# A change to a kernel

A Trainium2 kernel in Tile. Each change is traced through the code before it is run; then its result is given, and at the end why.

## The inputs

From the reference program:

~~~python
D_MODEL = 1024
BATCH = 1
SEQ = 512
DEPTH = 1
MEM_LEN = 256
EPS = 1e-6
MIX_WIDTH = D_MODEL
ML_WIDTH = MIX_WIDTH // 2
DA_WIDTH = MIX_WIDTH - ML_WIDTH
ML_HEADS = 4
ML_HEAD_DIM = ML_WIDTH // ML_HEADS
ML_CHUNK = 64
CONV_WIDTH = 4
DA_HEADS = 4
DA_VDIM = DA_WIDTH // DA_HEADS
DA_QK_DIM = DA_VDIM // 2
Q_BLOCK = 128
CA_HEADS = 4
CA_HEAD_DIM = D_MODEL // CA_HEADS
PEER_HEADS = 8
PEER_KEYS = 128
PEER_EXPERTS = PEER_KEYS * PEER_KEYS
PEER_TOPK = 16
PEER_DKEY = 128
PEER_HALF = PEER_DKEY // 2
PEER_BLOCK = 128
IN_SPLITS = (2 * ML_WIDTH,
             ML_WIDTH,
             ML_WIDTH,
             ML_HEADS,
             ML_HEADS,
             2 * DA_HEADS * DA_QK_DIM,
             2 * DA_HEADS * DA_QK_DIM,
             DA_WIDTH)
IN_WIDTH = sum(IN_SPLITS)
SPLIT_IDX = tuple(int(c) for c in np.cumsum(IN_SPLITS)[:-1])
kernel_name = "hymba_mlstm_diffattn_peer_layer"
~~~

The reference program's inputs, by name, type and shape:

~~~text
x: float32 [1, 512, 1024]
mem: float32 [1, 256, 1024]
norm_mix_g: float32 [1, 1024]
w_in: float32 [1, 1024, 3592]
conv_w: float32 [1, 4, 1024]
b_igate: float32 [1, 4]
b_fgate: float32 [1, 4]
ml_norm_g: float32 [1, 512]
lambda_q1: float32 [1, 64]
lambda_k1: float32 [1, 64]
lambda_q2: float32 [1, 64]
lambda_k2: float32 [1, 64]
da_norm_g: float32 [1, 512]
w_out: float32 [1, 1024, 1024]
norm_ca_g: float32 [1, 1024]
norm_mem_g: float32 [1, 1024]
w_cq: float32 [1, 1024, 1024]
w_ck: float32 [1, 1024, 1024]
w_cv: float32 [1, 1024, 1024]
w_co: float32 [1, 1024, 1024]
norm_ffn_g: float32 [1, 1024]
w_pq: float32 [1, 1024, 1024]
sub_keys: float32 [1, 8, 2, 128, 64]
peer_u: float32 [1, 16384, 1024]
peer_v: float32 [1, 16384, 1024]
final_norm_g: float32 [1024]
~~~

## The kernel

This version passes the check below. Parts that the changes do not touch are left out, as marked.

~~~python
from contextlib import ExitStack
import concourse.bass as bass
import concourse.tile as tile
from concourse import mybir
from concourse.masks import make_identity
from concourse._compat import with_exitstack
F32 = mybir.dt.float32
I32 = mybir.dt.int32
U32 = mybir.dt.uint32
F32R = mybir.dt.float32r
BF16 = mybir.dt.bfloat16
AF = mybir.ActivationFunctionType
OP = mybir.AluOpType
AX = mybir.AxisListType
PSUM = bass.MemoryType.PSUM
DRAM = bass.MemoryType.DRAM
P = 128
S = 512
D = 1024
ND = 8
MEM = 256
NB = S // P
EPS = 1e-6
NEG = -1.0e30
SLOPES = [2.0 ** (-2.0 * (h + 1)) for h in range(4)]
HEADS = 8
TOPK = 16
SLOTS = HEADS * TOPK
LAM_INIT = 0.2
NDENSE = 2
TD = NDENSE * P
U0A, U1A = (1,), ()
PACE = {"proj": 0.9, "ml": .8, "da": 1, "ca": 1.2, "route": 4, "W": .4, "dense": 2.1}
WJ = (("pool",), ("pool",))
WI = (("act", "dve", "abs", "dve"), ("act", "dve", "abs", "dve"))
LOW = ("pool",) * 8 + ('pool', 'dve', 'dve', 'dve', 'pool', 'dve', 'dve', 'dve')
LOW_FIRST = ('dve', 'dve', 'dve', 'dve', 'dve', 'dve', 'dve', 'dve')
PE_END = 111
def skewed(items, *stages, after=None):
    held = {}
    for i in range(len(items) + len(stages) - 1):
        for k, st in enumerate(stages):
            j = i - k
            if 0 <= j < len(items):
                held[j] = st(items[j], held.get(j))
                if k == len(stages) - 1:
                    del held[j]
        if after:
            after()
def at(t, *i):
    return tuple(x[i] for x in t) if isinstance(t, tuple) else t[i]
class Features:
    def __init__(self, parts):
        self.parts = parts
        self.per = ND // len(parts)
        self.split = isinstance(parts[0], tuple)
    def __call__(self, k, sl=slice(None)):
        return at(self.parts[k // self.per], slice(None), k % self.per, sl)
    def span(self, k, n, sl=slice(None)):
        k0 = k % self.per
        return at(self.parts[k // self.per], slice(None), slice(k0, k0 + n), sl)
def row_bcast(ap, n):
    return bass.AP(tensor=ap.tensor, offset=ap.offset, ap=[[0, P], [1, n]])
@with_exitstack
def layer_kernel(ctx, tc, x, mem, norm_mix_g, w_in, conv_w, b_igate, b_fgate, ml_norm_g,
                 lambda_q1, lambda_k1, lambda_q2, lambda_k2, da_norm_g, w_out, norm_ca_g,
                 norm_mem_g, w_cq, w_ck, w_cv, w_co, norm_ffn_g, w_pq, sub_keys, peer_u, peer_v,
                 final_norm_g, out):
    nc = tc.nc
    xf = x[0]
    w_in, w_out, w_cq, w_ck, w_cv, w_co, w_pq = (a[0] for a in (w_in, w_out, w_cq, w_ck, w_cv, w_co, w_pq))
    uf = peer_u[0]
    vf = peer_v[0]
    outf = out[0]
    const = ctx.enter_context(tc.tile_pool(name="const", bufs=1))
    keep = ctx.enter_context(tc.tile_pool(name="keep", bufs=1))
    dram = ctx.enter_context(tc.tile_pool(name="dram", bufs=1, space=DRAM))
    pctx = [ExitStack()]
    ctx.callback(lambda: pctx[0].close())
    def open_psum(name, **n):
        pctx[0].close()
        pool = pctx[0].enter_context(tc.tile_pool(name=name, bufs=1, space=PSUM))
        return [lambda nm, tag=tag, k=k: pool.tile([P, 512], F32, tag=tag, name=nm, bufs=k) for tag, k in n.items()]
    psums = open_psum("psumf", ps=3, pa=3, pb=2)
    def ps(name):
        return psums[0](name)
    def pa(name):
        return psums[1](name)
    def pb(name):
        return psums[2](name)
    ident = const.tile([P, P], F32, name="ident")
    make_identity(nc, ident)
    iota_n = const.tile([P, P], F32, name="iota_n")
    nc.gpsimd.iota(iota_n, pattern=[[1, P]], base=0, channel_multiplier=0,
                   allow_small_or_imprecise_dtypes=True)
    nhalf = const.tile([P, 4], F32, name="nhalf")
    nc.gpsimd.memset(nhalf, -0.5)
    iota_mk = const.tile([P, TOPK, TOPK], BF16, name="iota_mk")
    nc.vector.tensor_copy(iota_mk, iota_n[:, :TOPK].unsqueeze(2).to_broadcast([P, TOPK, TOPK]))
    zero_col = const.tile([P, 1], F32, name="zero_col")
    nc.gpsimd.memset(zero_col, 0.0)
    one_col = const.tile([P, 1], F32, name="one_col")
    nc.gpsimd.memset(one_col, 1.0)
    x2_d = dram.tile([S, D], F32, name="x2_d")
    h3_d = [dram.tile([P, D], F32, name=f"h3_d{i}") for i in range(NB)]
    def rstd_of(pool, ss, n, width, name, after=1.0, on_pool=False):
        r = pool.tile([P, n], F32, tag=f"rstd{n}", name=name, bufs=4)
# ... lines 108 to 113 left out
        v = pool.tile([P, n], F32, tag=f"rstv{n}", name=name + "v", bufs=2)
        t = pool.tile([P, n], F32, tag=f"rstt{n}", name=name + "t", bufs=2)
# ... lines 116 to 119 left out
        for _ in range(3):
# ... lines 121 to 127 left out
    bp = bctx.enter_context(tc.tile_pool(name="base", bufs=1))
    mp = fctx.enter_context(tc.tile_pool(name="mixers", bufs=1, side="right"))
    actx = ExitStack()
    home = [actx.enter_context(tc.tile_pool(name="first", bufs=1, side="right"))]
    rings = {"big": 4, "wr": 5, "wH": 2, "wL": 2}
    def ft(shape, tag, name, bufs=2, dt=F32):
        return home[0].tile(shape, dt, tag=tag, name=name, bufs=bufs)
    def mt(shape, tag, name, bufs=2, dt=F32):
        return mp.tile(shape, dt, tag=tag, name=name, bufs=bufs)
    def big(shape, name, dt=F32):
        return ft(shape, "big", name, bufs=rings["big"], dt=dt)
    group = [0]
    def whole(alloc):
        return lambda n, name: Features([alloc([P, ND, n], name)])
    def pair(n, name):
        if group[0]:
            return Features([tuple(big([P, ND, n], name + hl, F32R) for hl in "HL")])
        if n > P:
            return Features([big([P, ND, n], name)])
        return Features([u_tile(name, [P, ND, n])])
    def halves(n, name):
        if group[0]:
            return pair(n, name)
        per = min(ND, ND * P // n)
        return Features([tuple(u_tile(f"{name}{hl}{i}", [P, per, n], F32R) for hl in "HL") for i in range(ND // per)])
    def put(dst, src):
        if isinstance(dst, tuple):
            nc.scalar.copy(dst[0], src)
            nc.vector.tensor_sub(dst[1], src, dst[0].bitcast(F32))
        else:
            nc.scalar.copy(dst, src)
    def w2(name):
        return mt([P, 512], "w2", name, bufs=5)
    def w4(shape, name, dt=F32):
        return (home[0] if "w4" in rings else bp).tile(shape, dt, tag="w4", name=name, bufs=rings.get("w4", 3))
    def w_tile(shape, name):
        return ft(shape, "w", name, bufs=rings["w"])
    def w_chunk(src, c0, name):
        t = w_tile([P, ND, 256], name)
        nc.sync.dma_start(t, src[:, c0:c0 + 256].rearrange("(k p) c -> p k c", p=P))
        return t
    def load_x(src, T0, NT, name):
        t = big([P, NT, D], name)
        nc.sync.dma_start(t, src[T0 * P:(T0 + NT) * P, :].rearrange("(t p) d -> p t d", p=P))
        return t
    x_first = load_x(xf, 0, 1, "x0")
    rows = mp.tile([64, P], F32, name="rows")
# ... lines 175 to 180 left out
    cols = bp.tile([P, 64], F32, name="cols")
    nc.vector.tensor_copy(cols, cps[:, :64])
    wg = mp.tile([P, ND, 8], F32, name="wg")
    nc.sync.dma_start(wg, w_in[:, 2048:2056].rearrange("(k p) c -> p k c", p=P))
    wgs = tuple(mp.tile([P, ND, 8], F32R, name=f"wg{hl}") for hl in "HL")
    put(wgs, wg)
    def setup_small():
        g_ml = mp.tile([P, 512], F32, name="g_ml")
        nc.sync.dma_start(g_ml, row_bcast(ml_norm_g, 512))
        g_da = mp.tile([P, 512], F32, name="g_da")
        nc.sync.dma_start(g_da, row_bcast(da_norm_g, 512))
        g_ffn = bp.tile([P, D], F32, name="g_ffn")
# ... lines 193 to 196 left out
        lsum = mp.tile([P, 2], F32, name="lsum")
# ... lines 198 to 202 left out
        nlam = mp.tile([P, 1], F32, name="nlam")
# ... lines 204 to 208 left out
        skT = bp.tile([P, HEADS, P], F32, name="skT")
# ... lines 210 to 215 left out
    bi = mp.tile([4, 1], F32, name="bi")
    nc.sync.dma_start(bi, b_igate.rearrange("o h -> h o"))
    bf = mp.tile([4, 1], F32, name="bf")
    nc.sync.dma_start(bf, b_fgate.rearrange("o h -> h o"))
    caus = mp.tile([P, P], F32, name="caus")
# ... lines 221 to 229 left out
    for h in range(4):
        nb.append(mp.tile([P, S], F32, name=f"nb{h}"))
        nc.gpsimd.tensor_scalar(nb[h], dist, -SLOPES[h], None, op0=OP.mult)
    kT = mp.tile([P, 4, S], F32, name="kT")
    v1 = mp.tile([P, 4, 4, 132], F32, name="v1")
    nc.gpsimd.memset(v1[:, :, :, 128:132], 1.0)
    dakT = mp.tile([P, 4, S], F32, name="dakT")
    dav = mp.tile([P, 4, 512], F32, name="dav")
    zc = mp.tile([P, ND, 3], F32, name="zc")
    nc.gpsimd.memset(zc, 0.0)
    e_all = mp.tile([4, S], F32, name="e_all")
    Osc = mp.tile([4, 4], F32, name="Osc")
    nc.gpsimd.memset(Osc, 0.0)
    Qs = mp.tile([4, 5], F32, name="Qs")
    nc.gpsimd.memset(Qs, 0.0)
    EO = mp.tile([P, P], F32, name="EO")
    nc.gpsimd.memset(EO, 0.0)
    mk_d = dram.tile([P, ND, MEM], F32, name="mk_d")
    mv_d = dram.tile([P, 2, D], F32, name="mv_d")
    def three(o, l, r, start, stop):
        nc.tensor.matmul(o, lhsT=l[0], rhs=r[0], start=start, stop=False)
        nc.tensor.matmul(o, lhsT=l[0], rhs=r[1], start=False, stop=False)
        nc.tensor.matmul(o, lhsT=l[1], rhs=r[0], start=False, stop=stop)
    def product(o, l, r, start, stop):
        if isinstance(l, tuple):
            three(o, l, r, start, stop)
        else:
            nc.tensor.matmul(o, lhsT=l, rhs=r, start=start, stop=stop)
    lows = [0]
    def low(dst, src, high):
        kind = LOW[min(lows[0], len(LOW) - 8 + lows[0] % 8)] if group[0] else LOW_FIRST[lows[0] % 8]
        lows[0] += 1
        e = nc.gpsimd if kind == "pool" else nc.vector
        e.tensor_sub(dst, src, high.bitcast(F32))
    def w_parts(src, c0, name, split):
        for q in range(2):
            sh = [P, 4, 256]
            raw = ft(sh, "wr", f"{name}_{q}", bufs=rings["wr"])
            nc.sync.dma_start(raw, src[q * 512:(q + 1) * 512, c0:c0 + 256].rearrange("(k p) c -> p k c", p=P))
            if not split:
                yield range(4 * q, 4 * q + 4), raw
                continue
            if group[0] or rings["wH"] and lows[0] % 2:
                H = ft(sh, "wH", f"{name}H{q}", bufs=rings["wH"], dt=F32R)
            else:
                H = keep.tile(sh, F32R, tag="hv", name=f"{name}H{q}", bufs=2)
            L = ft(sh, "wL", f"{name}L{q}", bufs=rings["wL"], dt=F32R)
            nc.scalar.copy(H, raw)
            low(L, raw, H)
            yield range(4 * q, 4 * q + 4), (H, L)
    def sumsq(src, junk, name):
        ss = ft([P, 1], "ss", name, bufs=4)
        nc.scalar.activation(junk, src, AF.Square, accum_out=ss)
        return ss
    def to_features(src_tiles, gcol, name, alloc, gain_on_act=False):
        T = alloc(len(src_tiles) * P, name)
        for tt, st in enumerate(src_tiles):
            for q in range(2):
                tp = ps(f"{name}p{tt}{q}")
                for k in range(4):
                    kk = 4 * q + k
                    nc.tensor.transpose(tp[:, k * P:(k + 1) * P], st[:, kk * P:(kk + 1) * P], ident)
                tsl = slice(tt * P, (tt + 1) * P)
                dst = T.span(4 * q, 4, tsl)
                tpv = tp.rearrange("p (k t) -> p k t", k=4)
                if gcol is None:
                    put(dst, tpv)
                elif isinstance(dst, tuple) or gain_on_act:
                    for k in range(4):
                        col = gcol + 4 * q + k
                        g = cols[:, col:col + 1]
                        d = at(dst, slice(None), k)
                        h = d[0] if isinstance(d, tuple) else d
                        nc.scalar.activation(h, tpv[:, k, :], AF.Copy, scale=g)
# ... lines 304 to 309 left out
    def normed(tiles, gcol, name, on_pool, alloc):
        xs = []
        for tt, t in enumerate(tiles):
            o = w4([P, D], f"{name}x{tt}")
            r = rstd_of(home[0], sumsq(t, o, f"{name}s{tt}"), 1, D, f"{name}r{tt}", on_pool=on_pool)
            nc.vector.tensor_scalar(o, t, r[:, 0:1], None, op0=OP.mult)
            xs.append(o)
        return to_features(xs, gcol, name, alloc, gain_on_act=not on_pool)
    def proj_feat(src, c0, nf, T, n, name, evac, parts=w_parts):
        for c in range(nf // 2):
            o = [pa(f"{name}o{c}{j}") for j in range(2)]
            for ks, w in parts(src, c0 + c * 256, f"{name}w{c}", T.split):
                for j in range(2):
                    for k in ks:
                        product(o[j][:, :n], at(w, slice(None), k - ks[0], slice(j * P, (j + 1) * P)), T(k),
                                k == 0, k == ND - 1)
                    if ks[-1] == ND - 1:
                        evac(2 * c + j, o[j][:, :n])
            feed("proj", n // P)
    def proj_tok(src, c0, n, T, NT, name, evac, parts=w_parts):
        for c in range(0, n, 256):
            o = [pa(f"{name}o{c}_{tt}") for tt in range(NT)]
            for ks, w in parts(src, c0 + c, f"{name}w{c}", T.split):
                for tt in range(NT):
                    for k in ks:
                        product(o[tt][:, :256], T(k, slice(tt * P, (tt + 1) * P)), at(w, slice(None), k - ks[0]),
                                k == 0, k == ND - 1)
                    if ks[-1] == ND - 1:
                        evac(tt, c, o[tt][:, :256])
            feed("proj", NT)
    feeder, owed = [], [0.0]
    def feed(where, n=1):
        owed[0] += n * PACE[where]
        while owed[0] >= 1 and feeder:
            if next(feeder[0], None) is None:
                feeder.pop(0)
            else:
                owed[0] -= 1
    def mem_front():
        ms = [u_tile(f"mem{tt}") for tt in range(2)]
        for tt in range(2):
            nc.sync.dma_start(ms[tt], mem[0, tt * P:(tt + 1) * P, :])
        mT = normed(ms, 16, "mT", True, halves)
        mkT = big([P, ND, MEM], "mkT")
        def ev_k(f, o):
            nc.scalar.copy(mkT[:, f, :], o)
        proj_feat(w_ck, 0, ND, mT, MEM, "mk", ev_k)
        nc.sync.dma_start(mk_d, mkT)
        mv = big([P, 2, D], "mv")
        def ev_v(tt, c, o):
            nc.scalar.copy(mv[:, tt, c:c + 256], o)
        proj_tok(w_cv, 0, D, mT, 2, "mv", ev_v)
        nc.sync.dma_start(mv_d, mv)
    small, convs = [], [None]
    def queued_behind(ins, first):
        if first is not None:
            tc.add_manual_dep(ins.ins, first.ins.name,
                              mybir.DependencyInfo(mybir.DependencyClass.NoSync, mybir.DependencyReason.DATA))
    def mixers(T0, NT, hT):
        G = NT * P
        g = f"g{T0}_"
        gl = slice(T0 * P, T0 * P + G)
        gs = mt([P, 3, 8], "gs", f"gs{g}")
        for tt in range(NT):
            gp = ps(f"gp{g}{tt}")
            for k in range(ND):
                product(gp[:, :8], hT(k, slice(tt * P, (tt + 1) * P)), at(wgs if group[0] else wg, slice(None), k), k == 0, k == ND - 1)
            nc.scalar.copy(gs[:, tt, :], gp[:, :8])
        def row(name):
            return mt([4, G], "row", f"{name}{g}", bufs=6)
        ig, z, az, u, den = row("ig"), row("z"), row("az"), row("u"), row("dn")
        for dst, bias, w in ((ig, bi, 0), (z, bf, 1)):
            gr = ps(f"gr{g}{w}")
            for tt in range(NT):
                nc.tensor.transpose(gr[:4, tt * P:(tt + 1) * P], gs[:, tt, 4 * w:4 * w + 4], ident)
            nc.vector.tensor_scalar(dst, gr[:4, :G], bias[:, 0:1], None, op0=OP.add)
        nc.vector.scalar_tensor_tensor(az, z, -1.0, z, op0=OP.mult, op1=OP.max)
# ... lines 387 to 401 left out
        for tt in range(NT):
            T = T0 + tt
            sl = slice(tt * P, (tt + 1) * P)
            last = slice(tt * P + P - 1, tt * P + P)
            eb = e_all[:, T * P:(T + 1) * P]
            nc.vector.tensor_tensor_scan(c_[:, sl], one_col[:4].to_broadcast([4, P]), lf[:, sl], 0.0, op0=OP.mult, op1=OP.add)
# ... lines 408 to 412 left out
            for b in range(T + 1):
                nc.vector.tensor_scalar(EO[32 * b:32 * b + 4, :], e_all[:, b * P:(b + 1) * P],
                                        Osc[:, b:b + 1], None, op0=OP.add)
            ep = ps(f"ep{T}")
            nc.tensor.transpose(ep[:, :P], EO, ident)
            et = mt([P, P], "eo", f"eo{T}", bufs=3)
# ... lines 419 to 422 left out
        tp = ps(f"thp{g}")
        for tt in range(NT):
# ... lines 425 to 447 left out
        def ev_v(tt, c, o):
            h = c // P
            nc.scalar.copy(v1[:, T0 + tt, h:h + 2, 0:P], o.rearrange("p (h e) -> p h e", h=2))
# ... lines 451 to 455 left out
        def ev_o(tt, c, o):
            nc.scalar.activation(gsig[tt][:, c:c + 256], o, AF.Sigmoid)
            nc.vector.tensor_mul(gsig[tt][:, c:c + 256], gsig[tt][:, c:c + 256], g_ml[:, c:c + 256])
        proj_tok(w_in, 1536, 512, hT, NT, f"o{g}", ev_o)
        def ev_da(f, o):
            if f < 4:
                nc.scalar.mul(daqT[:, f, :], o, -0.125)
            else:
                nc.scalar.copy(dakT[:, f - 4, gl], o)
        proj_feat(w_in, 2056, 8, hT, G, f"da{g}", ev_da)
        def ev_dv(tt, c, o):
            nc.scalar.copy(dav[:, T0 + tt, c:c + 256], o)
# ... lines 468 to 514 left out
        for tt in range(NT):
# ... lines 516 to 521 left out
        def scores(it, _):
            tt, h = it
            T = T0 + tt
            L = (T + 1) * P
# ... lines 526 to 538 left out
        def combined(it, got):
            tt, h = it
            T = T0 + tt
            L = (T + 1) * P
# ... lines 543 to 555 left out
        def attended(it, got):
            tt, h = it
            T = T0 + tt
# ... lines 559 to 571 left out
        for tt in range(NT):
# ... lines 573 to 581 left out
        for tt in range(NT):
            nc.sync.dma_start(xs[tt], xf[(T0 + tt) * P:(T0 + tt + 1) * P, :])
        def ev_x(tt, c, o):
            nc.vector.tensor_add(xs[tt][:, c:c + 256], xs[tt][:, c:c + 256], o)
        proj_tok(w_out, 0, D, mixT, NT, f"wo{g}", ev_x)
        return xs
    def tail(blocks, xs, on_pool, one, turn):
        G = len(blocks) * P
        g = f"t{blocks[0]}_"
        g_ffn = small[2]
        chunks = {}
        def resident(src, c0, name, split=False):
            if name not in chunks:
                chunks[name] = w_chunk(src, c0, name)
            return [(range(ND), chunks[name])]
# ... lines 597 to 602 left out
        def ev_q(f, o):
            nc.scalar.mul(qc[:, f, :], o, 0.0625)
# ... lines 605 to 610 left out
        def attend(j, _):
            T = blocks[j]
# ... lines 613 to 627 left out
            def c_turned(h, pe):
                tp = ps(f"ct{T}{h}")
                for k in range(2):
                    nc.tensor.transpose(tp[:, k * P:(k + 1) * P], pe[:, k * P:(k + 1) * P], ident)
                pT = ft([P, 2, P], "ac", f"pT{T}{h}", bufs=2)
                nc.scalar.copy(pT, tp[:, :MEM].rearrange("p (k t) -> p k t", k=2))
                return pT
            def c_attended(h, pT):
                o = pb(f"co{T}{h}")
                for k in range(2):
                    for m_ in range(2):
                        nc.tensor.matmul(o[:, k * P:(k + 1) * P],
                                         lhsT=mv[:, m_, (2 * h + k) * P:(2 * h + k + 1) * P],
                                         rhs=pT[:, m_, :], start=m_ == 0, stop=m_ == 1)
                put(oT.span(2 * h, 2), o[:, :MEM].rearrange("p (k t) -> p k t", k=2))
# ... lines 643 to 646 left out
            def ev_c(_, c, o):
                nc.vector.tensor_add(xt[:, c:c + 256], xt[:, c:c + 256], o)
# ... lines 649 to 659 left out
        def asked(j, fT):
            T = blocks[j]
            pq = one([P, HEADS, P], f"pq{T}")
            def ev_p(f, o):
                nc.scalar.copy(pq[:, f, :], o)
            proj_feat(w_pq, 0, ND, fT, P, f"pq{g}" if group[0] else f"pq{T}", ev_p, parts)
            turn(T, pq)
        skewed(range(len(blocks)), attend, mixed, asked)
    def key_scores(T, pq, tile_):
        skT = small[4]
        scs = []
        for q in range(2):
            sc = tile_([P, 8, P], f"sc{T}{q}")
            sp2 = [ps(f"rs{T}{q}{c}") for c in range(2)]
            for w in range(4):
                for c in range(2):
                    h = 4 * q + w
                    nc.tensor.matmul(sp2[c][:, w * P:(w + 1) * P],
                                     lhsT=pq[64 * c:64 * c + 64, h, :],
                                     rhs=skT[64 * c:64 * c + 64, h, :], start=True, stop=True)
            for c in range(2):
                nc.scalar.copy(sc[:, 4 * c:4 * c + 4, :], sp2[c].rearrange("p (a n) -> p a n", a=4))
            scs.append(sc)
        return scs
    def route(T, scs, dense, tile_):
        gate = ft([P, SLOTS], "gate", f"gate{T}", bufs=1) if dense else keep.tile([P, SLOTS], F32, tag="gate", name=f"gate{T}", bufs=2)
        eidx = None if dense else keep.tile([P, SLOTS], I32, tag="eidx", name=f"eidx{T}", bufs=2)
        If = ft([P, SLOTS], "If", f"If{T}", bufs=1)
        Jf = ft([P, SLOTS], "Jf", f"Jf{T}", bufs=1)
        for q in range(2):
            sc = scs[q]
            tv = ft([P, 8, TOPK], "tv", f"tv{T}{q}", bufs=1)
            ti = ft([P, 8, TOPK], "ti", f"ti{T}{q}", bufs=1, dt=U32)
            for hc in range(8):
                a = sc[:, hc, :]
# ... lines 695 to 702 left out
            tvv = tv.rearrange("p (c h) k -> p h c k", c=2)
            for r0, r1, n in ((0, 4, 16), (4, 16, 4)):
                at = 0 if r0 == 0 else 64
                dst = cand[:, :, at:at + (r1 - r0) * n].rearrange("p h (a b) -> p h a b", b=n)
                sh = [P, 4, r1 - r0, n]
                nc.vector.tensor_tensor(dst, tvv[:, :, 0, r0:r1].unsqueeze(3).to_broadcast(sh),
                                        tvv[:, :, 1, :n].unsqueeze(2).to_broadcast(sh), op=OP.add)
            bv = ft([P, 4, TOPK], "bv", f"bv{T}{q}", bufs=1)
            bj = ft([P, 4, TOPK], "bj", f"bj{T}{q}", bufs=1, dt=U32)
            for h in range(4):
                a = cand[:, h, :]
# ... lines 714 to 717 left out
                nc.vector.max_index(bj[:, h, 8:], bv[:, h, 8:], a)
            ab = ft([P, 4, 64], "ab", f"ab{T}{q}", bufs=1, dt=U32)
            abf = ft([P, 4, 64], "abf", f"abf{T}{q}", bufs=1)
            rc = ft([P, 2, 64], "rc", f"rc{T}{q}", bufs=1, dt=BF16)
            bjf = bj.rearrange("p h k -> p (h k)")
            for r, (op, v) in enumerate(((OP.logical_shift_right, 4), (OP.logical_shift_right, 2),
                                         (OP.bitwise_and, 15), (OP.bitwise_and, 3))):
                nc.vector.tensor_scalar(ab[:, r, :], bjf, v, None, op0=op)
# ... lines 726 to 729 left out
            nc.vector.tensor_add(rc[:, 1, :], abf[:, 2, :], abf[:, 3, :])
            sl = slice(64 * q, 64 * q + 64)
            eq = tile_([P, 8, 256], f"eq{T}{q}", BF16)
            tb = tile_([P, 8, 256], f"tb{T}{q}", BF16)
            nc.scalar.copy(tb.rearrange("p c (m k) -> p c m k", k=TOPK), tf.unsqueeze(3).to_broadcast([P, 8, TOPK, TOPK]))
            for c in range(2):
                nc.vector.tensor_tensor(eq[:, 4 * c:4 * c + 4, :].rearrange("p h (m k) -> p h m k", k=TOPK),
# ... lines 737 to 742 left out
            for c, dst in ((0, If), (1, Jf)):
                e = eq[:, 4 * c:4 * c + 4, :]
                nc.vector.tensor_add(dst[:, sl].rearrange("p (h k) -> p h k", h=4), e[:, :, :16], e[:, :, 16:32])
            if not dense:
                nc.vector.scalar_tensor_tensor(eidx[:, sl], If[:, sl], float(P), Jf[:, sl], op0=OP.mult, op1=OP.add)
            gt = gate[:, sl].rearrange("p (h k) -> p h k", h=4)
            nc.vector.tensor_tensor(gt, bv, bv[:, :, 0:1].to_broadcast([P, 4, TOPK]), op=OP.subtract)
# ... lines 750 to 753 left out
            nc.vector.tensor_tensor(gt, gt, gsum.unsqueeze(2).to_broadcast([P, 4, TOPK]), op=OP.mult)
            feed("route")
        if not dense:
            return eidx, gate
        tr = ft([P, 3, P], "tr", f"tr{T}")
        tp = ps(f"trp{T}")
        for i, t in enumerate((If, Jf, gate)):
            nc.tensor.transpose(tp[:, i * P:(i + 1) * P], t, ident)
        nc.scalar.copy(tr, tp[:, :3 * P].rearrange("p (a t) -> p a t", a=3))
        return tr
    def u_tile(name, shape=(P, D), dt=F32):
        return keep.tile(list(shape), dt, tag="u", name=name, bufs=4)
    def gather(src, eidx, s, name):
        u = u_tile(name)
        g = nc.gpsimd.indirect_dma_start(out=u, out_offset=None, in_=src,
                                         in_offset=bass.IndirectOffsetOnAxis(ap=eidx[:, s:s + 1], axis=0))
        if in_step[0] or on_pe[0]:
            tc.keep_in_program_order(g)
        return u
    def finish(blocks, ys):
        dma = nc.gpsimd if blocks[0] < NB - NDENSE else nc.sync
        x2s = []
        for T in blocks:
            x2s.append(u_tile(f"x2_{T}"))
            dma.dma_start(x2s[-1], x2_d[T * P:(T + 1) * P, :])
        gf = u_tile(f"gf{blocks[0]}")
        dma.dma_start(gf, row_bcast(final_norm_g, D))
        rs = []
        for T, x2, y in zip(blocks, x2s, ys):
            if isinstance(y, list):
                for n in range(2):
                    sl = slice(n * 512, (n + 1) * 512)
                    nc.vector.tensor_add(x2[:, sl], x2[:, sl], y[n])
                y = keep.tile([P, D], F32, tag="hv", name=f"yj{T}", bufs=2)
            else:
                nc.vector.tensor_add(x2, x2, y)
            ss = keep.tile([P, 1], F32, tag="yss", name=f"yss{T}", bufs=2)
            nc.scalar.activation(y, x2, AF.Square, accum_out=ss)
            rs.append(rstd_of(keep, ss, 1, D, f"yr{T}", on_pool=True))
        for T, x2, r in zip(blocks, x2s, rs):
            for n in range(2):
                sl = slice(n * 512, (n + 1) * 512)
                nc.vector.scalar_tensor_tensor(x2[:, sl], x2[:, sl], r[:, 0:1], gf[:, sl], op0=OP.mult, op1=OP.mult)
                nc.sync.dma_start(outf[T * P:(T + 1) * P, sl], x2[:, sl])
    in_step = [False]
    coefs, on_pe, lane = {}, [False], [None]
    def sparse_dots(T, eidx, gate, aside):
        h3 = keep.tile([P, D], F32, tag="hv", name=f"h3k{T}", bufs=2)
        nc.sync.dma_start(h3, h3_d[T])
        act = keep.tile([P, SLOTS], F32, tag="act", name=f"act{T}", bufs=1)
        for s in range(SLOTS):
            u = gather(uf, eidx, s, f"u{T}_{s}")
            if s % 8 in aside:
                nc.gpsimd.tensor_tensor(u, u, h3, op=OP.mult)
                nc.scalar.activation(u, u, AF.Copy, accum_out=act[:, s:s + 1])
            else:
                nc.vector.scalar_tensor_tensor(u, u, 1.0, h3, op0=OP.mult, op1=OP.mult,
                                               accum_out=act[:, s:s + 1])
            yield s
        nc.scalar.activation(act, act, AF.Gelu)
        nc.vector.tensor_mul(gate, act, gate)
        coefs[T] = gate
    def sparse_sums(T, eidx):
        act = coefs[T]
        acc = keep.tile([P, D], F32, tag="hv", name=f"vacc{T}", bufs=2)
        pe, last = None, None
        for s in range(SLOTS):
            v = gather(vf, eidx, s, f"v{T}_{s}")
            c = act[:, s:s + 1]
            if on_pe[0] and 0 < s <= PE_END:
                if pe is None:
                    pe = [pa(f"vpe{T}{n}") for n in range(2)]
                dg = rp.tile([P, P], F32, tag="dg", name=f"dg{T}_{s}", bufs=3)
                nc.scalar.activation(dg, ident, AF.Copy, scale=c)
                for n in range(2):
                    nc.tensor.matmul(pe[n], lhsT=dg, rhs=v[:, n * 512:(n + 1) * 512],
                                     start=last is None, stop=s == PE_END)
                last = s
            elif s == 0:
                nc.vector.tensor_scalar(acc, v, c, None, op0=OP.mult)
            else:
                nc.vector.scalar_tensor_tensor(acc, v, c, acc, op0=OP.mult, op1=OP.add)
            if pe and s == PE_END:
                for n in range(2):
                    sl = slice(n * 512, (n + 1) * 512)
                    nc.vector.tensor_add(acc[:, sl], acc[:, sl], pe[n])
                pe = None
            lane[0] = pe
            yield s
        finish([T], [acc])
    def tiles(t, n):
        return [t[:, tt, :] for tt in range(n)]
    x1 = mixers(0, 1, normed([x_first[:, 0, :]], 0, "hT0", True, pair))
    pqs = {}
    tail([0], x1, True, w4, pqs.__setitem__)
    actx.close()
    group[0] = 1
    lows[0] = 0
    home[0] = fctx.enter_context(tc.tile_pool(name="second", bufs=1, side="right", reuse_waits="tile"))
    rings.update({"big": 3, "wr": 3, "wH": 2, "wL": 2})
    x_next = load_x(xf, 1, 3, "x1")
    hT1 = normed([x_next[:, tt, :] for tt in range(3)], 0, "hT1", True, pair)
    r0 = route(0, key_scores(0, pqs[0], w4), False, w4)
    feeder.append(sparse_dots(0, *r0, aside=U0A))
    feeder.append(sparse_sums(0, r0[0]))
    x1 = mixers(1, 3, hT1)
    fctx.close()
    rp = rctx.enter_context(tc.tile_pool(name="routes", bufs=1, side="right", reuse_waits="tile"))
    home[0] = bctx.enter_context(tc.tile_pool(name="tail", bufs=1, reuse_waits="tile"))
    rings.update({"big": 2, "w": 8, "w4": 6})
    scs = {}
    def wide(shape, name):
        return rp.tile(shape, F32, tag="sc", name=name, bufs=4)
    def scratch(shape, name, dt=F32):
        return rp.tile(shape, dt, tag="rt", name=name, bufs=2)
    def score(T, pq):
        scs[T] = key_scores(T, pq, wide)
    order = [2, 3, 1]
    tail(order, [x1[T - 1] for T in order], True, w4, score)
    bctx.close()
    home[0] = rp
    psums[:] = open_psum("psumd", ps=4, pa=4)
    on_pe[0] = True
    trs = [route(T, scs[T], True, scratch) for T in (2, 3)]
    r1 = route(1, scs[1], False, scratch)
    feeder.append(sparse_dots(1, *r1, aside=U1A))
    feeder.append(sparse_sums(1, r1[0]))
    wp = ctx.enter_context(tc.tile_pool(name="wpool", bufs=1, reuse_waits="tile"))
    W = wp.tile([P, P, TD], F32, name="W")
    op = rctx.enter_context(tc.tile_pool(name="onehot", bufs=1, reuse_waits="tile"))
    for tt in range(NDENSE):
        tr = trs[tt]
        ng = op.tile([P, P], F32, tag="ng", name=f"ng{tt}", bufs=2)
        nc.scalar.mul(ng, tr[:, 2, :], -1.0)
        for t4 in range(0, P, 4):
            oj = op.tile([P, 4, P], F32, tag="oj", name=f"oj{tt}{t4}", bufs=4)
            oi = op.tile([P, 4, P], F32, tag="oi", name=f"oi{tt}{t4}", bufs=4)
            wps = ps(f"wps{tt}{t4}")
            kj, ki = (k[tt][t4 // 4 % len(k[tt])] for k in (WJ, WI))
            rj, ri, rg = (tr[:, a, t4:t4 + 4] for a in (1, 0, 2))
            for kind, o, r in ((kj, oj, rj), (ki, oi, ri)):
# ... lines 895 to 917 left out
            for q in range(4):
                nc.tensor.matmul(wps[:, q * P:(q + 1) * P], lhsT=oj[:, q, :], rhs=oi[:, q, :],
                                 start=True, stop=True)
            feed("W")
            c0 = tt * P + t4
            nc.scalar.copy(W[:, :, c0:c0 + 4], wps.rearrange("p (t i) -> p i t", t=4))
    rctx.close()
    dp = ctx.enter_context(tc.tile_pool(name="dense", bufs=1, side="right", reuse_waits="tile"))
    early = {}
    def wt_(shape, tag, name, bufs, dt=F32):
        return early.pop(name, None) or dp.tile(shape, dt, tag=tag, name=name, bufs=bufs)
    for tag, names, n, dt in (("uL", ("uL00", "uL01"), 512, F32R), ("vL", ("vL00", "vL01"), 512, F32R),
                              ("vH", ("vH00", "vH01"), 512, F32R), ("vR", ("vd00", "vd01"), 512, F32)):
        for nm in names:
            early[nm] = dp.tile([P, n], dt, tag=tag, name=nm, bufs=3 if tag == "vR" else 2)
    hH = dp.tile([P, ND, TD], F32R, name="hH")
    hL = dp.tile([P, ND, TD], F32R, name="hL")
    for tt in range(NDENSE):
        for q in range(2):
            f = wt_([P, 512], "ud" if tt and q else "uH", f"h3d{tt}{q}", 3)
            nc.sync.dma_start(f, h3_d[NB - NDENSE + tt][:, q * 512:(q + 1) * 512])
            fv = f.rearrange("p (k t) -> p k t", k=4)
            sl = (slice(None), slice(4 * q, 4 * q + 4), slice(tt * P, (tt + 1) * P))
            nc.scalar.copy(hH[sl], fv)
            nc.vector.tensor_sub(hL[sl], fv, hH.bitcast(F32)[sl])
    acc = [[pa(f"acc{tt}{n}") for n in range(2)] for tt in range(NDENSE)]
    uT, vs, pp = {}, {}, {}
    def load_u(i):
        uT[i] = []
        for q in range(2):
            u = wt_([P, 512], "ud", f"ud{i}{q}", 3)
            nc.sync.dma_start(u, uf[i * P:(i + 1) * P, q * 512:(q + 1) * 512])
            tp = ps(f"ut{i}{q}")
            for k in range(4):
                nc.tensor.transpose(tp[:, k * P:(k + 1) * P], u[:, k * P:(k + 1) * P], ident)
            H = wt_([P, 512], "uH", f"uH{i}{q}", 3, F32R)
            L = wt_([P, 512], "uL", f"uL{i}{q}", 2, F32R)
            nc.scalar.copy(H, tp)
            nc.vector.tensor_sub(L, tp, H.bitcast(F32))
            uT[i].append((H, L))
    def load_v(i):
        vs[i] = []
        for n in range(2):
            v = wt_([P, 512], "vR", f"vd{i}{n}", 3)
            L = wt_([P, 512], "vL", f"vL{i}{n}", 2, F32R)
            H = wt_([P, 512], "vH", f"vH{i}{n}", 2, F32R)
            nc.sync.dma_start(v, vf[i * P:(i + 1) * P, n * 512:(n + 1) * 512])
            nc.scalar.copy(H, v)
            nc.gpsimd.tensor_sub(L, v, H.bitcast(F32))
            vs[i].append((H, L))
    def apply_u(i):
        o = ps(f"ua{i}")
        for q in range(2):
            H, L = uT[i][q]
            for k in range(4):
                kk = 4 * q + k
                sl = slice(k * P, (k + 1) * P)
                three(o[:, :TD], (H[:, sl], L[:, sl]), (hH[:, kk, :], hL[:, kk, :]), kk == 0, kk == ND - 1)
        del uT[i]
        a = wt_([P, TD], "ga", f"ga{i}", 1)
        nc.scalar.activation(a, o[:, :TD], AF.Gelu)
        nc.vector.tensor_mul(a, a, W[:, i, :])
        H = wt_([P, TD], "pH", f"pH{i}", 2, F32R)
        L = wt_([P, TD], "pL", f"pL{i}", 2, F32R)
        nc.scalar.copy(H, a)
        nc.vector.tensor_sub(L, a, H.bitcast(F32))
        pp[i] = (H, L)
    def apply_v(i):
        H, L = pp.pop(i)
        for tt in range(NDENSE):
            sl = slice(tt * P, (tt + 1) * P)
            for n in range(2):
                three(acc[tt][n], (H[:, sl], L[:, sl]), vs[i][n], i == 0, i == P - 1)
        del vs[i]
    while lane[0]:
        feed("W")
    on_pe[0] = False
    in_step[0] = True
    for i in range(P + 2):
        feed("dense")
        if i < P:
            load_u(i)
        if 1 <= i <= P:
            load_v(i - 1)
            apply_u(i - 1)
        if i >= 2:
            apply_v(i - 2)
    owed[0] = 1e9
    feed("dense")
    finish([2, 3], acc)
_INS = ["x", "mem", "norm_mix_g", "w_in", "conv_w", "b_igate", "b_fgate", "ml_norm_g", "lambda_q1", "lambda_k1",
        "lambda_q2", "lambda_k2", "da_norm_g", "w_out", "norm_ca_g", "norm_mem_g", "w_cq", "w_ck", "w_cv", "w_co",
        "norm_ffn_g", "w_pq", "sub_keys", "peer_u", "peer_v", "final_norm_g"]
_OUTS = [((1, S, D), "float32")]
def kernel(**inputs):
    import numpy as _np
    import concourse.bacc as _bacc
    import concourse.tile as _tile
    from concourse import mybir as _mybir
    from concourse.bass_utils import run_bass_kernel_spmd as _run
    nc = _bacc.Bacc("TRN2", target_bir_lowering=False, num_devices=1)
    arrays, args = {}, []
    for name in _INS:
        a = _np.ascontiguousarray(inputs[name])
        arrays[f"in_{name}_dram"] = a
        args.append(nc.dram_tensor(f"in_{name}_dram", a.shape, _mybir.dt.from_np(a.dtype), kind="ExternalInput").ap())
    for i, (shape, dtype) in enumerate(_OUTS):
        dt = _mybir.dt.from_np(_np.dtype(dtype))
        args.append(nc.dram_tensor(f"out_{i}_dram", shape, dt, kind="ExternalOutput").ap())
    with _tile.TileContext(nc, schedule_with_timeline_sim=True) as tc:
# ... lines 1028 to 1031 left out
~~~

## The check

Each version is built for the chip and then run in the instruction-level simulator with its race detector on. The run must end, and the outputs must be finite and agree with the reference within bounds. A version can fail by a data race, a semaphore race, a deadlock, NaN or inf, wrong values, a read of memory that it has not written, or a refusal by the build. The simulator fills memory that was never written with NaN and refuses most reads of bytes that still belong to an earlier tile. Tile gives a tile its slot at its first write; tiles of one tag take their slots in the order in which the code first writes them, while other ready work may be reordered; a deadlock over slots is found when the kernel is built.

## Change 1, to the kernel above

~~~diff
--- before.py
+++ after.py
@@ -30,7 +30,7 @@
 NDENSE = 2
 TD = NDENSE * P
 U0A, U1A = (1,), ()
-PACE = {"proj": 0.9, "ml": .8, "da": 1, "ca": 1.2, "route": 4, "W": .4, "dense": 2.1}
+PACE = {"proj": 0.9, "ml": .8, "da": 1, "ca": 1.2, "route": 4, "W": .6, "half": 1.05}
 WJ = (("pool",), ("pool",))
 WI = (("act", "dve", "abs", "dve"), ("act", "dve", "abs", "dve"))
 LOW = ("pool",) * 8 + ('pool', 'dve', 'dve', 'dve', 'pool', 'dve', 'dve', 'dve')
@@ -65,7 +65,7 @@
 def layer_kernel(ctx, tc, x, mem, norm_mix_g, w_in, conv_w, b_igate, b_fgate, ml_norm_g,
                  lambda_q1, lambda_k1, lambda_q2, lambda_k2, da_norm_g, w_out, norm_ca_g,
                  norm_mem_g, w_cq, w_ck, w_cv, w_co, norm_ffn_g, w_pq, sub_keys, peer_u, peer_v,
-                 final_norm_g, out):
+                 final_norm_g, peer_ut, out):
     nc = tc.nc
     xf = x[0]
     w_in, w_out, w_cq, w_ck, w_cv, w_co, w_pq = (a[0] for a in (w_in, w_out, w_cq, w_ck, w_cv, w_co, w_pq))
@@ -338,6 +338,7 @@
                         evac(tt, c, o[tt][:, :256])
             feed("proj", NT)
     feeder, owed = [], [0.0]
+    in_step, on_pe, in_psum = [False], [False], [None]
     def feed(where, n=1):
         owed[0] += n * PACE[where]
         while owed[0] >= 1 and feeder:
@@ -763,13 +764,21 @@
         return tr
     def u_tile(name, shape=(P, D), dt=F32):
         return keep.tile(list(shape), dt, tag="u", name=name, bufs=4)
+    to_gather, ahead = [], []
     def gather(src, eidx, s, name):
         u = u_tile(name)
         g = nc.gpsimd.indirect_dma_start(out=u, out_offset=None, in_=src,
                                          in_offset=bass.IndirectOffsetOnAxis(ap=eidx[:, s:s + 1], axis=0))
-        if in_step[0] or on_pe[0]:
+        if on_pe[0]:
             tc.keep_in_program_order(g)
         return u
+    def gathered():
+        while to_gather and len(ahead) < (4 if in_step[0] else 1):
+            ahead.append(gather(*to_gather.pop(0)))
+        return ahead.pop(0)
+    def plan(T, eidx):
+        for src, c in ((uf, "u"), (vf, "v")):
+            to_gather.extend((src, eidx, s, f"{c}{T}_{s}") for s in range(SLOTS))
     def finish(blocks, ys):
         dma = nc.gpsimd if blocks[0] < NB - NDENSE else nc.sync
         x2s = []
@@ -795,14 +804,19 @@
                 sl = slice(n * 512, (n + 1) * 512)
                 nc.vector.scalar_tensor_tensor(x2[:, sl], x2[:, sl], r[:, 0:1], gf[:, sl], op0=OP.mult, op1=OP.mult)
                 nc.sync.dma_start(outf[T * P:(T + 1) * P, sl], x2[:, sl])
-    in_step = [False]
-    coefs, on_pe, lane = {}, [False], [None]
+    coefs, lane = {}, [None]
     def sparse_dots(T, eidx, gate, aside):
-        h3 = keep.tile([P, D], F32, tag="hv", name=f"h3k{T}", bufs=2)
-        nc.sync.dma_start(h3, h3_d[T])
+        if in_psum[0]:
+            tmp = u_tile(f"h3s{T}")
+            nc.sync.dma_start(tmp, h3_d[T])
+            h3 = in_psum[0](f"h3p{T}")
+            nc.scalar.copy(h3, tmp)
+        else:
+            h3 = keep.tile([P, D], F32, tag="hv", name=f"h3k{T}", bufs=2)
+            nc.sync.dma_start(h3, h3_d[T])
         act = keep.tile([P, SLOTS], F32, tag="act", name=f"act{T}", bufs=1)
         for s in range(SLOTS):
-            u = gather(uf, eidx, s, f"u{T}_{s}")
+            u = gathered()
             if s % 8 in aside:
                 nc.gpsimd.tensor_tensor(u, u, h3, op=OP.mult)
                 nc.scalar.activation(u, u, AF.Copy, accum_out=act[:, s:s + 1])
@@ -815,10 +829,10 @@
         coefs[T] = gate
     def sparse_sums(T, eidx):
         act = coefs[T]
-        acc = keep.tile([P, D], F32, tag="hv", name=f"vacc{T}", bufs=2)
+        acc = in_psum[0](f"vaccp{T}") if in_psum[0] else keep.tile([P, D], F32, tag="hv", name=f"vacc{T}", bufs=2)
         pe, last = None, None
         for s in range(SLOTS):
-            v = gather(vf, eidx, s, f"v{T}_{s}")
+            v = gathered()
             c = act[:, s:s + 1]
             if on_pe[0] and 0 < s <= PE_END:
                 if pe is None:
@@ -854,6 +868,7 @@
     x_next = load_x(xf, 1, 3, "x1")
     hT1 = normed([x_next[:, tt, :] for tt in range(3)], 0, "hT1", True, pair)
     r0 = route(0, key_scores(0, pqs[0], w4), False, w4)
+    plan(0, r0[0])
     feeder.append(sparse_dots(0, *r0, aside=U0A))
     feeder.append(sparse_sums(0, r0[0]))
     x1 = mixers(1, 3, hT1)
@@ -876,8 +891,6 @@
     on_pe[0] = True
     trs = [route(T, scs[T], True, scratch) for T in (2, 3)]
     r1 = route(1, scs[1], False, scratch)
-    feeder.append(sparse_dots(1, *r1, aside=U1A))
-    feeder.append(sparse_sums(1, r1[0]))
     wp = ctx.enter_context(tc.tile_pool(name="wpool", bufs=1, reuse_waits="tile"))
     W = wp.tile([P, P, TD], F32, name="W")
     op = rctx.enter_context(tc.tile_pool(name="onehot", bufs=1, reuse_waits="tile"))
@@ -921,52 +934,60 @@
             feed("W")
             c0 = tt * P + t4
             nc.scalar.copy(W[:, :, c0:c0 + 4], wps.rearrange("p (t i) -> p i t", t=4))
+    owed[0] = 1e9
+    feed("W")
+    owed[0] = 0.0
+    on_pe[0] = False
     rctx.close()
+    pools = pctx[0].enter_context
+    pctx[0].close()
+    pq_ = pctx[0].enter_context(tc.tile_pool(name="psume", bufs=1, space=PSUM))
+    in_psum[0] = lambda nm: pq_.tile([P, D], F32, tag="hv", name=nm, bufs=1)
     dp = ctx.enter_context(tc.tile_pool(name="dense", bufs=1, side="right", reuse_waits="tile"))
-    early = {}
-    def wt_(shape, tag, name, bufs, dt=F32):
-        return early.pop(name, None) or dp.tile(shape, dt, tag=tag, name=name, bufs=bufs)
-    for tag, names, n, dt in (("uL", ("uL00", "uL01"), 512, F32R), ("vL", ("vL00", "vL01"), 512, F32R),
-                              ("vH", ("vH00", "vH01"), 512, F32R), ("vR", ("vd00", "vd01"), 512, F32)):
-        for nm in names:
-            early[nm] = dp.tile([P, n], dt, tag=tag, name=nm, bufs=3 if tag == "vR" else 2)
+    def half(tag, name, bufs, dt=F32):
+        return dp.tile([P, 512], dt, tag=tag, name=name, bufs=bufs)
     hH = dp.tile([P, ND, TD], F32R, name="hH")
     hL = dp.tile([P, ND, TD], F32R, name="hL")
     for tt in range(NDENSE):
         for q in range(2):
-            f = wt_([P, 512], "ud" if tt and q else "uH", f"h3d{tt}{q}", 3)
+            f = half("uH", f"h3d{tt}{q}", 4)
             nc.sync.dma_start(f, h3_d[NB - NDENSE + tt][:, q * 512:(q + 1) * 512])
             fv = f.rearrange("p (k t) -> p k t", k=4)
             sl = (slice(None), slice(4 * q, 4 * q + 4), slice(tt * P, (tt + 1) * P))
             nc.scalar.copy(hH[sl], fv)
             nc.vector.tensor_sub(hL[sl], fv, hH.bitcast(F32)[sl])
-    acc = [[pa(f"acc{tt}{n}") for n in range(2)] for tt in range(NDENSE)]
-    uT, vs, pp = {}, {}, {}
+    acc = [[pq_.tile([P, 512], F32, tag="acc", name=f"acc{tt}{n}", bufs=4) for n in range(2)] for tt in range(NDENSE)]
+    plan(1, r1[0])
+    feeder.append(sparse_dots(1, *r1, aside=U1A))
+    feeder.append(sparse_sums(1, r1[0]))
+    raw_u, raw_v, uT, vs, pp, uo = {}, {}, {}, {}, {}, {}
     def load_u(i):
+        raw_u[i] = keep.tile([P, D], F32, tag="hv", name=f"ud{i}", bufs=2)
+        nc.sync.dma_start(raw_u[i], peer_ut[i])
+    def load_v(i):
+        raw_v[i] = [half("vR", f"vd{i}{n}", 3) for n in range(2)]
+        for n in range(2):
+            nc.sync.dma_start(raw_v[i][n], vf[i * P:(i + 1) * P, n * 512:(n + 1) * 512])
+    def split_u(i):
         uT[i] = []
+        r = raw_u.pop(i)
         for q in range(2):
-            u = wt_([P, 512], "ud", f"ud{i}{q}", 3)
-            nc.sync.dma_start(u, uf[i * P:(i + 1) * P, q * 512:(q + 1) * 512])
-            tp = ps(f"ut{i}{q}")
-            for k in range(4):
-                nc.tensor.transpose(tp[:, k * P:(k + 1) * P], u[:, k * P:(k + 1) * P], ident)
-            H = wt_([P, 512], "uH", f"uH{i}{q}", 3, F32R)
-            L = wt_([P, 512], "uL", f"uL{i}{q}", 2, F32R)
-            nc.scalar.copy(H, tp)
-            nc.vector.tensor_sub(L, tp, H.bitcast(F32))
+            sl = slice(q * 512, (q + 1) * 512)
+            H = half("uH", f"uH{i}{q}", 4, F32R)
+            L = half("uL", f"uL{i}{q}", 3, F32R)
+            nc.scalar.copy(H, r[:, sl])
+            nc.vector.tensor_sub(L, r[:, sl], H.bitcast(F32))
             uT[i].append((H, L))
-    def load_v(i):
+    def split_v(i):
         vs[i] = []
-        for n in range(2):
-            v = wt_([P, 512], "vR", f"vd{i}{n}", 3)
-            L = wt_([P, 512], "vL", f"vL{i}{n}", 2, F32R)
-            H = wt_([P, 512], "vH", f"vH{i}{n}", 2, F32R)
-            nc.sync.dma_start(v, vf[i * P:(i + 1) * P, n * 512:(n + 1) * 512])
+        for n, v in enumerate(raw_v.pop(i)):
+            H = half("vH", f"vH{i}{n}", 3, F32R)
+            L = half("vL", f"vL{i}{n}", 2, F32R)
             nc.scalar.copy(H, v)
             nc.gpsimd.tensor_sub(L, v, H.bitcast(F32))
             vs[i].append((H, L))
     def apply_u(i):
-        o = ps(f"ua{i}")
+        o = uo[i] = pq_.tile([P, 512], F32, tag="ua", name=f"ua{i}", bufs=2)
         for q in range(2):
             H, L = uT[i][q]
             for k in range(4):
@@ -974,36 +995,53 @@
                 sl = slice(k * P, (k + 1) * P)
                 three(o[:, :TD], (H[:, sl], L[:, sl]), (hH[:, kk, :], hL[:, kk, :]), kk == 0, kk == ND - 1)
         del uT[i]
-        a = wt_([P, TD], "ga", f"ga{i}", 1)
+    def gate_u(i):
+        o = uo[i]
+        a = o[:, TD:2 * TD]
         nc.scalar.activation(a, o[:, :TD], AF.Gelu)
         nc.vector.tensor_mul(a, a, W[:, i, :])
-        H = wt_([P, TD], "pH", f"pH{i}", 2, F32R)
-        L = wt_([P, TD], "pL", f"pL{i}", 2, F32R)
+        H = dp.tile([P, TD], F32R, tag="pH", name=f"pH{i}", bufs=2)
         nc.scalar.copy(H, a)
-        nc.vector.tensor_sub(L, a, H.bitcast(F32))
+        pp[i] = H
+    def low_p(i):
+        H = pp[i]
+        L = dp.tile([P, TD], F32R, tag="pL", name=f"pL{i}", bufs=2)
+        nc.vector.tensor_sub(L, uo.pop(i)[:, TD:2 * TD], H.bitcast(F32))
         pp[i] = (H, L)
     def apply_v(i):
         H, L = pp.pop(i)
-        for tt in range(NDENSE):
-            sl = slice(tt * P, (tt + 1) * P)
-            for n in range(2):
+        for n in range(2):
+            for tt in range(NDENSE):
+                sl = slice(tt * P, (tt + 1) * P)
                 three(acc[tt][n], (H[:, sl], L[:, sl]), vs[i][n], i == 0, i == P - 1)
         del vs[i]
-    while lane[0]:
-        feed("W")
-    on_pe[0] = False
     in_step[0] = True
-    for i in range(P + 2):
-        feed("dense")
-        if i < P:
-            load_u(i)
-        if 1 <= i <= P:
-            load_v(i - 1)
-            apply_u(i - 1)
-        if i >= 2:
-            apply_v(i - 2)
+    load_u(0)
+    load_u(1)
+    load_v(0)
+    with tc.manual_schedule(engines={mybir.EngineType.PE, mybir.EngineType.DVE, mybir.EngineType.Activation,
+                                     mybir.EngineType.Pool}):
+        split_u(0)
+        for i in range(P + 1):
+            if i + 2 < P:
+                load_u(i + 2)
+            if i + 1 < P:
+                load_v(i + 1)
+            if i < P:
+                apply_u(i)
+            if i + 1 < P:
+                split_u(i + 1)
+            feed("half")
+            if i < P:
+                gate_u(i)
+            feed("half")
+            if i < P:
+                low_p(i)
+                split_v(i)
+            if i >= 1:
+                apply_v(i - 1)
     owed[0] = 1e9
-    feed("dense")
+    feed("half")
     finish([2, 3], acc)
 _INS = ["x", "mem", "norm_mix_g", "w_in", "conv_w", "b_igate", "b_fgate", "ml_norm_g", "lambda_q1", "lambda_k1",
         "lambda_q2", "lambda_k2", "da_norm_g", "w_out", "norm_ca_g", "norm_mem_g", "w_cq", "w_ck", "w_cv", "w_co",
@@ -1017,8 +1055,10 @@
     from concourse.bass_utils import run_bass_kernel_spmd as _run
     nc = _bacc.Bacc("TRN2", target_bir_lowering=False, num_devices=1)
     arrays, args = {}, []
-    for name in _INS:
-        a = _np.ascontiguousarray(inputs[name])
+    laid = dict(inputs)
+    laid["peer_ut"] = _np.asarray(inputs["peer_u"]).reshape(P, P, ND, P).transpose(0, 3, 2, 1).reshape(P, P, D)
+    for name in _INS + ["peer_ut"]:
+        a = _np.ascontiguousarray(laid[name])
         arrays[f"in_{name}_dram"] = a
         args.append(nc.dram_tensor(f"in_{name}_dram", a.shape, _mybir.dt.from_np(a.dtype), kind="ExternalInput").ap())
     for i, (shape, dtype) in enumerate(_OUTS):
~~~

### Trace

1. Hunks, in order.
   - `PACE`: drops "dense", adds "half" at 1.05, and changes "W" to .6.
   - Signature: new DRAM input `peer_ut`.
   - `in_step, on_pe, in_psum` are created earlier.
   - `gather` keeps order only under `on_pe`. `gathered`/`plan` form a lookahead queue over tag u (4 slots).
   - `sparse_dots`/`sparse_sums` put h3 and acc in PSUM when `in_psum` is set.
   - `plan(0)` is added; block 1's feeders move behind the W phase.
   - After W: drain, close `psumd`, open `psume` with tags hv, acc, ua.
   - The dense pool tags are resized. u is loaded already transposed into keep tag hv.
   - The gate goes into the upper half of ua. `apply_v` swaps its loops.
   - The dense loop sits under `manual_schedule` for PE, DVE, Activation and Pool.
   - The host builds `peer_ut`.

2. Names. Is "dense" still fed? All its calls become `feed("half")`, and the W loop uses "W". `in_psum` is a list holding None before any generator runs. Argument order is `_INS + ["peer_ut"]` and then outs, matching `final_norm_g, peer_ut, out`. The call itself is in left-out lines of `kernel`.

3. Layout of `peer_ut`. The reshape gives [i, j, k, d]; transpose(0,3,2,1) gives [i, d, k, j]; the last reshape puts column k*128+j on row d. The removed transposes wrote `tp[d, k*P + j]` for four k per q. Now `r[:, q*512:(q+1)*512]` holds kk = 4q+k at the same columns, and `H[:, sl]` reads k*128 within it. For q=1, k=2: kk=6, column 768, which is 512+256. The values agree.

4. PSUM space. hv [P,1024] fp32 is 4 KiB, two banks, one buffer. acc is 4 banks and ua is 2. The sum is 8 of 8. Does anything still ask the closed `psumd`? `ps` was used by `load_u` and `apply_u`, both rewritten. `pa` remains only under `on_pe[0]`, now False. Block 0's `pe` ends at s=111 inside the drain, before the close.

5. SBUF space in dp. Old: uL 4, vL 4, vH 4, vR 6, ud 6, uH 6, ga 1, pH 2, pL 2 = 35 KiB. New: uH 8, uL 6, vH 6, vL 4, vR 6, pH 2, pL 2 = 34 KiB. hH and hL are unchanged, so the pool shrinks by 1 KiB. keep's hv tiles stay at 4 KiB by two.

6. Operand legality with PSUM. The PSUM page of the Trainium skill says that GpSimd cannot touch PSUM and that a VectorE instruction may take one tensor input from it.
   - `nc.gpsimd.tensor_tensor(u, u, h3)` runs only for `s % 8 in aside`; block 1 has `U1A = ()`, so never with a PSUM h3.
   - `scalar_tensor_tensor(u, u, 1.0, h3)`: only h3 is in PSUM.
   - `scalar_tensor_tensor(acc, v, c, acc)`: v and c are in SBUF, so one PSUM input.
   - `tensor_mul(a, a, W[:, i, :])`: one. `tensor_sub(L, uo..., H)`: one.
   - `finish`: `tensor_add(x2, x2, y)` has one, and the Square writes y in fp32 from ACT. `rstd_of` on Pool takes `ss` from keep. All PSUM writes are fp32, so the 4-byte write rule holds.
   - The two-bank operands step along one partition; the SBUF page reports PSUM accesses by VectorE and ScalarE carrying on into the next bank.

7. Bank sharing inside ua. PE writes `o[:, :256]`; ACT Gelu writes columns 256:512; DVE multiplies; ACT copies H; DVE subtracts H. Could the last ACT read and DVE read collide? DVE needs H, which the ACT copy produces, so they are ordered. ua{i+2} by PE needs ua{i}'s slot, released after `low_p(i)`. Its start=True matmul clears written bits in that bank only, and nothing accumulates on the gate half. Each acc tile owns its bank, with start at i=0 and stop at 127.

8. Gather queue. Block 0: the limit is 1, so each call gathers and pops, as before. `plan(0)` precedes any feed of those generators. Block 1: `in_step` is True. At trip s=0, `h3s1` takes one u slot, then four gathers are issued; the fourth needs the slot of `h3s1`, freed by `nc.scalar.copy(h3, tmp)`, which the code issues before. At trip s, ahead holds three and the new gather needs the slot of the tile used at s-1, whose DVE reader stands earlier. At the dots-sums border, ahead holds v0..v2, popped in that order. After v127, both lists are empty, so `finish([1])` finds its two u slots from consumed tiles.

9. Single hv slot in PSUM: h3p1 is last read at dot 127; vaccp1 is first written by `tensor_scalar(acc, v, c)` at sum 0, later on the same DVE. No overlap of lifetimes.

10. Feed count. owed is reset to 0; 129 trips at 2.1 give about 270 steps against 256, so `finish([1])` falls near trip 122 inside the manual block. It uses no keep hv tile, because acc is not a list. The ending feed finds an empty list. `finish([2, 3], acc)` uses two hv slots after ud126 and ud127 are consumed.

11. hv slots for u. Trip 0: ud0 and ud1 are held; `load_u(2)` needs ud0, read by `split_u(0)`, which is before it. Trip 60: `load_u(62)` needs ud60, split at trip 59. Last: `load_u(127)` at 125 needs ud125, split at 124. Closed.

12. vR, 3 slots. At trip 0, vd10 takes the third; vd11 needs vd00, released by `split_v(0)`, later in the code. Is this a cycle? SP is outside the manual set, and `split_v(0)` needs only vd00, vd01 and its own slots. Nothing ahead of it on ACT or Pool needs vd11, so it runs and vd11 follows.

13. vH (3) and vL (2) against `apply_v(i-1)`, which stands after `split_v(i)`. At trip 1: vH00 and vH01 are held, vH10 takes the third, and vH11 needs vH00; vL10 needs vL00. Both are freed by the n=0 half of `apply_v(0)` on PE. Can PE get there? PE order is apply_u(0), apply_u(1), apply_v(0). apply_u(1) needs `split_u(1)` from trip 0 and a second ua slot. apply_v(0) needs pH0, pL0, vH0x and vL0x, all issued in trip 0. None needs vH11 or vL10. With n outermost, both tt for n=0 finish first, so vH00 and vL00 go free; n=1 then frees vL01 for vL11. ACT and Pool wait on PE, and PE waits only on earlier ACT, DVE and Pool work. At trip 127 the same holds, and trip 128 has only `apply_v(127)`.

14. Remaining slots. uL (3): uL{i+1}1 needs uL{i}0, read by apply_u(i), earlier. uH (4): two pairs, the first reusing the h3d tiles already consumed into hH and hL. pH and pL (2): pH{i} needs apply_v(i-2), issued in trip i-1. No backward wait appears.

15. Gather order without `keep_in_program_order`: Pool is in the manual set and all 256 gathers of block 1 fall inside it. Tile still tracks eidx and u. Left-out lines of `route` and `rstd_of` are not judged.

16. Weighing: no fault was found. The riskiest access is the vH/vL write waiting for a later-coded PE read; it closes through PE's independence from trip i's split. The residual risk is a slot deadlock if manual ordering is stricter than per-engine. The forecast is a pass.

Verdict before the run: it passes the check (chance of passing: 80 in 100).

### Result

The version passed the check. It also gave the right result on a Trainium2 chip.

## Why change 1 passed

A near version deadlocked:

~~~text
DeadlockException: Deadlock detected!
Tile gf0_9183 (needed by I-9184, InstDMACopy from kernel.py::789) is waiting for a slot of tag 'u' of pool 'keep' (bufs=4); all of that tag's slots are held by u1_0_9040, u1_1_9106, u1_2_9115, x2_0_9181.
Tile vd61_9145 (needed by I-9147, InstDMACopy from kernel.py::969) is waiting for a slot of tag 'vR' of pool 'dense' (bufs=3); all of that tag's slots are held by vd50_9069, vd51_9070, vd60_9144.
Tile ud9_9316 (needed by I-9317, InstDMACopy from kernel.py::965) is waiting for a slot of tag 'hv' of pool 'keep' (bufs=2); all of that tag's slots are held by ud7_9142, ud8_9241.
[cut]
~~~

From that version to this one:

~~~diff
--- before.py
+++ after.py
@@ -31,5 +31,5 @@
 TD = NDENSE * P
 U0A, U1A = (1,), ()
-PACE = {"proj": 0.9, "ml": .8, "da": 1, "ca": 1.2, "route": 4, "W": .4, "half": 1.05}
+PACE = {"proj": 0.9, "ml": .8, "da": 1, "ca": 1.2, "route": 4, "W": .6, "half": 1.05}
 WJ = (("pool",), ("pool",))
 WI = (("act", "dve", "abs", "dve"), ("act", "dve", "abs", "dve"))
@@ -935,6 +935,7 @@
             c0 = tt * P + t4
             nc.scalar.copy(W[:, :, c0:c0 + 4], wps.rearrange("p (t i) -> p i t", t=4))
-    while lane[0]:
-        feed("W")
+    owed[0] = 1e9
+    feed("W")
+    owed[0] = 0.0
     on_pe[0] = False
     rctx.close()
~~~

The easiest place to break was tag `u` of `keep`, 4 slots, where lookahead crosses from block 0 to block 1. `gathered()` refills to `(4 if in_step[0] else 1)` from one queue, and `finish` claims `x2_` and `gf` tiles in the same tag.

The near version left the drain at `while lane[0]:`, once the PE part had ended. Block 0's last sums therefore ran in the dense loop with `in_step` True and `plan(1, r1[0])` already queued. Its last calls of `gathered()` fetched block 1 tiles, leaving three in `ahead`. The message shows this: `u` held by `u1_0`, `u1_1`, `u1_2`, `x2_0`, with `gf0` waiting. Those `u1` tiles are read only after `finish([0])`, in the next generator. The `vR` and `hv` waits are likely consequences.

Here the pace of .6 allows about 13 more steps over the 64 `feed("W")` calls of the W loop, which covers the 10 sums left, and `owed[0] = 1e9` with one more `feed("W")` would empty whatever was still left in the feeder before `plan(1, ...)` and `in_step[0] = True`, so `x2_0` and `gf0` meet an empty `ahead`. `finish([1])` is safe because the queue has ended.

The deciding rule, from the code and the message: five live tiles cannot share four slots when the release comes later in program order and is itself held behind the tile that waits for the slot.

The trace in hindsight. Step 8 decided it, with step 4's drain: block 0 gathers under limit 1, and `finish([1])` meets empty lists. It states block 0's limit without naming the drain before `in_step[0] = True` as what secures it, and step 16 ranks vH/vL as riskiest although the near version stuck first on `u`.

One detail is false: step 4 puts the end of block 0's `pe` inside the drain. In the near version `x2_0_9181` falls between `ud7_9142` and `ud8_9241`, so `finish([0])` came in trip 5, after at most 12 feeds of 1.05. Those are fewer than the 16 sums that follow s=111, so `pe` had already ended in the W loop, and it ends no later there at the faster pace. Step 4's conclusion, that it ends before the close, holds. Recounted: 34 against 35 KiB in `dense`, 8 PSUM banks, and `finish([1])` in feed 245 of 1.05, hence trip 122.

The pass settles step 16's doubt about manual ordering and slots for this build; the chip run gave the right result. Steps 2, 6 and 15 touch left-out lines: the call in `kernel`, `rstd_of` on Pool, and `route`.

To carry over. When a lookahead queue spans several consumers that share one slot tag, count the prefetched tiles of the next consumer still live when the current one allocates its closing tiles. Check that the earlier consumer is drained before the deeper lookahead and the next plan begin.
